# A change to a kernel

A Trainium2 kernel in Tile for eight cores. Each change is traced through the code before it is run; then its result is given, and at the end why.

## The reference

~~~python
import math
import jax, jax.numpy as jnp
from jax import lax
import numpy as np
D_MODEL = 1024
BATCH = 1
SEQ = 1024
DEPTH = 1
CHUNK = 64
N_META = 16
N_HEADS = 8
HEAD_DIM = 64
V_HEAD_DIM = 2 * HEAD_DIM
ATT_QK = N_HEADS * 2 * HEAD_DIM
ATT_V = N_HEADS * V_HEAD_DIM
CONV_CH = D_MODEL
CONV_K = 31
D_FF = 2816
FFN_CONV_K = 3
QB = 128
NEG_INF = -1e30
IN_COLS = 2 * ATT_QK + ATT_V + 2 * CONV_CH + 2 * D_MODEL
kernel_name = "hybrid_diffattn_conformer_conv_stream_block"
def _rms(x, w, eps=1e-6):
    xf = x.astype(jnp.float32)
    y = xf * lax.rsqrt(jnp.mean(xf * xf, axis=-1, keepdims=True) + eps)
    return (y * w.astype(jnp.float32)).astype(x.dtype)
def _layernorm(x, w, b, eps=1e-5):
    xf = x.astype(jnp.float32)
    mu = jnp.mean(xf, axis=-1, keepdims=True)
    xc = xf - mu
    y = xc * lax.rsqrt(jnp.mean(xc * xc, axis=-1, keepdims=True) + eps)
    return (y * w.astype(jnp.float32) + b.astype(jnp.float32)).astype(x.dtype)
def _causal_dwconv(x, w, b):
    k, c = w.shape
    y = lax.conv_general_dilated(
        x, w[:, None, :].astype(x.dtype), window_strides=(1,), padding=[(k - 1, 0)],
        dimension_numbers=('NWC', 'WIO', 'NWC'), feature_group_count=c)
    return y + b.astype(x.dtype)
def _diff_attention(q, k, v, lam, cid):
    b, lp = q.shape[0], q.shape[1]
    nblk = lp // QB
    qf = q.astype(jnp.float32) * (HEAD_DIM ** -0.5)
    kf = k.astype(jnp.float32)
    vf = v.astype(jnp.float32)
    def block(i):
        start = i * QB
        qb = lax.dynamic_slice_in_dim(qf, start, QB, axis=1)
        qc = lax.dynamic_slice_in_dim(cid, start, QB, axis=0)
        s = jnp.einsum('bqhmd,bkhmd->bhmqk', qb, kf)
        mask = cid[None, :] <= qc[:, None]
        p = jax.nn.softmax(jnp.where(mask, s, NEG_INF), axis=-1)
        a = p[:, :, 0] - lam * p[:, :, 1]
        return jnp.einsum('bhqk,bkhe->bqhe', a, vf)
    o = lax.map(block, jnp.arange(nblk))
    return jnp.moveaxis(o, 0, 1).reshape(b, lp, N_HEADS, V_HEAD_DIM)
def setup_float32(seed: int = 0) -> dict:
    key = jax.random.key(0)
    ks = jax.random.split(key, 24)
    f32 = jnp.float32
    nrm = lambda k, shape, scale: (jax.random.normal(k, shape, f32) * scale)
    gain = lambda k, shape: 1.0 + 0.05 * jax.random.normal(k, shape, f32)
    L = DEPTH
    return {
        "x": nrm(ks[0], (BATCH, SEQ, D_MODEL), 1.0),
        "meta_tokens": nrm(ks[1], (N_META, D_MODEL), 0.5),
        "norm_mix_w": gain(ks[2], (L, D_MODEL)),
        "w_in": nrm(ks[3], (L, D_MODEL, IN_COLS), D_MODEL ** -0.5),
        "lambda_q1": nrm(ks[4], (L, HEAD_DIM), 0.1),
        "lambda_k1": nrm(ks[5], (L, HEAD_DIM), 0.1),
        "lambda_q2": nrm(ks[6], (L, HEAD_DIM), 0.1),
        "lambda_k2": nrm(ks[7], (L, HEAD_DIM), 0.1),
        "subln_w": gain(ks[8], (L, V_HEAD_DIM)),
        "conv_dw_w": nrm(ks[9], (L, CONV_K, CONV_CH), CONV_K ** -0.5),
        "conv_dw_b": nrm(ks[10], (L, CONV_CH), 0.02),
        "conv_ln_w": gain(ks[11], (L, CONV_CH)),
        "conv_ln_b": nrm(ks[12], (L, CONV_CH), 0.02),
        "w_conv_out": nrm(ks[13], (L, CONV_CH, D_MODEL), CONV_CH ** -0.5),
        "w_out": nrm(ks[14], (L, D_MODEL, D_MODEL), D_MODEL ** -0.5),
        "norm_ffn_w": gain(ks[15], (L, D_MODEL)),
        "w_up": nrm(ks[16], (L, D_MODEL, 2 * D_FF), D_MODEL ** -0.5),
        "ffn_dw_w": nrm(ks[17], (L, FFN_CONV_K, 2 * D_FF), FFN_CONV_K ** -0.5),
        "ffn_dw_b": nrm(ks[18], (L, 2 * D_FF), 0.02),
        "w_down": nrm(ks[19], (L, D_FF, D_MODEL), D_FF ** -0.5),
        "norm_final_w": gain(ks[20], (D_MODEL,)),
    }
def reference_float32(x, meta_tokens, norm_mix_w, w_in, lambda_q1, lambda_k1, lambda_q2, lambda_k2,
              subln_w, conv_dw_w, conv_dw_b, conv_ln_w, conv_ln_b, w_conv_out, w_out,
              norm_ffn_w, w_up, ffn_dw_w, ffn_dw_b, w_down, norm_final_w):
    b, s, d = x.shape
    total = s + N_META
    lp = ((total + QB - 1) // QB) * QB
    meta = jnp.broadcast_to(meta_tokens[None].astype(x.dtype), (b, N_META, d))
    h = jnp.concatenate([meta, x], axis=1)
    h = jnp.pad(h, ((0, 0), (0, lp - total), (0, 0)))
    pos = jnp.arange(lp)
    cid = jnp.where(pos < N_META, 0, (pos - N_META) // CHUNK + 1)
    splits = [ATT_QK, 2 * ATT_QK, 2 * ATT_QK + ATT_V,
              2 * ATT_QK + ATT_V + 2 * CONV_CH, 2 * ATT_QK + ATT_V + 2 * CONV_CH + D_MODEL]
    for l in range(DEPTH):
        lambda_init = 0.8 - 0.6 * math.exp(-0.3 * l)
        n = _rms(h, norm_mix_w[l])
        z = n @ w_in[l]
        q, k, v, glu, g_att, g_conv = jnp.split(z, splits, axis=-1)
        lam = (jnp.exp(jnp.sum(lambda_q1[l].astype(jnp.float32) * lambda_k1[l].astype(jnp.float32)))
               - jnp.exp(jnp.sum(lambda_q2[l].astype(jnp.float32) * lambda_k2[l].astype(jnp.float32)))
               + lambda_init)
        q = q.reshape(b, lp, N_HEADS, 2, HEAD_DIM)
        k = k.reshape(b, lp, N_HEADS, 2, HEAD_DIM)
        v = v.reshape(b, lp, N_HEADS, V_HEAD_DIM)
        o = _diff_attention(q, k, v, lam, cid)
        y_att = (_rms(o, subln_w[l]) * (1.0 - lambda_init)).reshape(b, lp, ATT_V).astype(h.dtype)
        u = glu[..., :CONV_CH] * jax.nn.sigmoid(glu[..., CONV_CH:])
        u = _causal_dwconv(u, conv_dw_w[l], conv_dw_b[l])
        u = jax.nn.silu(_layernorm(u, conv_ln_w[l], conv_ln_b[l]))
        y_conv = u @ w_conv_out[l]
        m = jax.nn.sigmoid(g_att) * y_att + jax.nn.sigmoid(g_conv) * y_conv
        h = h + m @ w_out[l]
        n2 = _rms(h, norm_ffn_w[l])
        up = _causal_dwconv(n2 @ w_up[l], ffn_dw_w[l], ffn_dw_b[l])
        gate, val = jnp.split(up, 2, axis=-1)
        h = h + (jax.nn.silu(gate) * val) @ w_down[l]
    out = _rms(h, norm_final_w)
    return out[:, N_META:N_META + s]
_drawn_inputs = setup_float32
def setup_float32(seed=0):
    import zlib
    import numpy as np
    out = dict(_drawn_inputs(seed))
    spreads = {}
    factors = {'lambda_k1': 4.194,
     'lambda_q2': 4.465,
     'conv_dw_b': 4.839,
     'conv_ln_w': 2.966,
     'conv_ln_b': 8.0,
     'ffn_dw_b': 4.263,
     'subln_w': 3.628,
     'norm_ffn_w': 2.941}
    for name, (base, spread) in spreads.items():
        noise = np.random.default_rng([zlib.crc32(name.encode()), seed]).standard_normal(out[name].shape)
        drawn = base * np.exp(spread * noise) if base else spread * noise
        out[name] = __import__('jax').numpy.asarray(drawn.astype(out[name].dtype))
    for name, factor in factors.items():
        out[name] = (out[name] * factor).astype(out[name].dtype)
    return out
def setup_inputs():
    return {k: jnp.asarray(v).astype(jnp.bfloat16) for k, v in setup_float32(0).items()}
def reference(**inputs):
    out = reference_float32(**{k: v.astype(jnp.float32) for k, v in inputs.items()})
    return jax.tree.map(lambda v: v.astype(jnp.bfloat16), out)
~~~

## The kernel

This version passes the check below. Parts that the changes do not touch are left out, as marked.

~~~python
import concourse.bass as bass
import concourse.tile as tile
from concourse import mybir
from concourse.masks import make_identity
BF = mybir.dt.bfloat16
F32 = mybir.dt.float32
ACT = mybir.ActivationFunctionType
ALU = mybir.AluOpType
AX = mybir.AxisListType
GROUPS = [list(range(8))]
NP = 1040
CHUNKS = [(0, 400), (400, 784), (784, 1040)]
SEC = {"q": 0, "k": 1, "v": 2, "ga": 3, "gb": 4, "gatt": 5, "gconv": 6}
# ... lines 14 to 19 left out
def kernel(tc, ins, outs):
    nc = tc.nc
    V, S, G, T, SY = nc.vector, nc.scalar, nc.gpsimd, nc.tensor, nc.sync
    x = ins["x"]
    out = outs[0]
    pid = SY.partition_id()
    from contextlib import ExitStack
    with ExitStack() as es:
        arena = es.enter_context(tc.tile_pool(name="arena", bufs=1))
        const = es.enter_context(tc.tile_pool(name="const", bufs=1))
        work = es.enter_context(tc.tile_pool(name="work", bufs=1))
        small = es.enter_context(tc.tile_pool(name="small", bufs=4))
        att_es = ExitStack()
        dram = es.enter_context(tc.tile_pool(name="dram", bufs=1, space=bass.MemoryType.DRAM))
        rot = att_es.enter_context(tc.tile_pool(name="rot", bufs=2))
        att = att_es.enter_context(tc.tile_pool(name="att", bufs=1))
# ... lines 36 to 44 stand in the diff
        w_o = arena.tile([128, 8, 1024], BF, name="w_o", offset=16384)
        nT = arena.tile([128, 8, NP], BF, name="nT", offset=90112)
        wi = {}
        for n, s in SEC.items():
            wi[n] = arena.tile([128, 8, 128], BF, name=f"wi_{n}", offset=106752 + 2048 * s)
        XOFF = 32768
        U4OFF = 121088
        ident = const.tile([128, 128], BF, name="ident")
        make_identity(nc, ident[:])
        ones_inv = const.tile([128, 128], BF, name="ones_inv")
        V.memset(ones_inv[:], 1.0 / 1024)
        identf = const.tile([128, 128], F32, name="identf")
        V.tensor_copy(identf[:], ident[:])
        onesf = const.tile([128, 128], F32, name="onesf")
# ... lines 59 to 64 stand in the diff
            n = o.shape[0]
# ... lines 66 to 72 stand in the diff
        V.memset(vec1[:], 0.0)
        V.memset(vec2[:], 0.0)
        def rows(name, n):
            a = ins[name]
            a = a[0] if len(a.shape) == 2 else a
            return a.rearrange("(r c) -> r c", c=128)
        for j in range(8):
            xt.append(arena.tile([128, 1024], BF, name=f"x{j}", offset=XOFF + 2048 * j))
            (S if j % 2 else SY).dma_start(xt[j][:], x[0, 128 * j:128 * (j + 1), :])
            if j == 1:
                S.dma_start(vec1[0:8, :], rows("norm_mix_w", 8))
        def load_wi(n):
            src = ins["w_in"][0].rearrange("(k p) c -> p k c", p=128)
            SY.dma_start(wi[n][:], src[:, :, bass.ds(pid * 128 + SEC[n] * 1024, 128)])
        for n in ["gb", "ga", "k", "q", "v", "gconv", "gatt"]:
            load_wi(n)
        cw = const.tile([8, 4, 128], BF, name="cw")
        V.memset(cw[:], 0.0)
        wsrc = ins["conv_dw_w"][0]
        SY.dma_start(cw[0:7], wsrc[0:28, :].rearrange("(s r) c -> s r c", r=4))
        SY.dma_start(cw[7:8, 0:3], wsrc[28:31, :].rearrange("(s r) c -> s r c", r=3))
        lam4 = const.tile([128, 4, 64], BF, name="lam4")
        for q, n in enumerate(["lambda_q1", "lambda_k1", "lambda_q2", "lambda_k2"]):
            SY.dma_start(lam4[:, q, :], ins[n][0:1, :].to_broadcast([128, 64]))
        SY.dma_start(vec1[8:16, :], rows("conv_ln_w", 8))
        SY.dma_start(vec1[16:24, :], rows("conv_ln_b", 8))
        SY.dma_start(vec1[24:32, :], rows("norm_ffn_w", 8))
        SY.dma_start(vec1[32:76, :], rows("ffn_dw_b", 44))
        SY.dma_start(vec1[76:77, :], ins["conv_dw_b"][:, :])
        SY.dma_start(vec1[77:78, :], ins["subln_w"][:, :])
# ... lines 103 to 176 stand in the diff
        T.transpose(pv2[:], vec2[:], ident[:])
        V.tensor_copy(VC2[:], pv2[:, 0:88])
        lnh = const.tile([128, 16], F32, name="lnh")
        V.tensor_single_scalar(lnh[:], VC1[:, 8:24], 0.5, ALU.mult)
        subw = const.tile([128, 1], F32, name="subw")
        V.tensor_single_scalar(subw[:], VC1[:, 77:78], 0.8, ALU.mult)
        wffn = VC1[:, 24:32]
        bff = VC1[:, 32:76]
        cb = VC1[:, 76:77]
        fw = [VC1[:, 80:124], VC2[:, 0:44], VC2[:, 44:88]]
        lp = const.tile([128, 2, 64], F32, name="lp")
        V.tensor_tensor(lp[:], lam4[:, 0::2, :], lam4[:, 1::2, :], ALU.mult)
        ls = const.tile([128, 2], F32, name="ls")
        V.tensor_reduce(ls[:], lp[:], AX.X, ALU.add)
        le = const.tile([128, 2], F32, name="le")
        S.activation(le[:], ls[:], ACT.Exp)
        nlam = const.tile([128, 1], F32, name="nlam")
        V.tensor_scalar(nlam[:], le[:, 1:2], le[:, 0:1], -0.2, ALU.subtract, ALU.add)
        cw4 = const.tile([128, 4, 8], F32, name="cw4")
        pc = psf([128, 4, 8], BF, "pc")
        cwg = const.tile([8, 4, 4, 32], BF, name="cwg")
        V.tensor_copy(cwg[:], cw[:].rearrange("s r (g c) -> s g r c", g=4))
        for g in range(4):
            T.transpose(pc[:, g, :], cwg[:, g].rearrange("s r c -> s (r c)"), ident[0:8, 0:8])
        V.tensor_single_scalar(cw4[:], pc[:], 0.5, ALU.mult)
        m32 = const.tile([128, 32], BF, name="m32")
        V.tensor_copy(m32[0:32], ident[0:32, 0:32])
        for r in range(1, 4):
            V.tensor_copy(m32[32 * r:32 * r + 32], ident[32 * r:32 * r + 32, 32 * r:32 * r + 32])
        WC = const.tile([128, 32, 32], BF, name="WC")
        G.tensor_tensor(WC[:], m32[:].unsqueeze(1).to_broadcast([128, 32, 32]),
                        cw4[:].rearrange("p g s -> p (g s)").unsqueeze(2).to_broadcast([128, 32, 32]), ALU.mult)
        def windows(dst, c):
            t0, t1 = CHUNKS[c]
            lo = max(t0, 16)
            s0 = (lo - 16) // 128
            n = (t1 - lo) // 128
# ... lines 214 to 326 stand in the diff
                for g in range(4):
                    T.matmul(p[32 * g:32 * g + 32, 0:n], WC[:, g * 8 + s, :], U4[:, g, t0 + 4 * s:t0 + 4 * s + n],
                             start=(s == 0), stop=(s == 7), tile_position=(0, 32 * g))
            dst, off = windows(S1[:, :, 0, :], c)
# ... lines 331 to 343 stand in the diff
            tc.add_manual_dep(d.ins, w_in_flight[-3 if len(w_in_flight) > 2 else 0].ins.name,
                              mybir.DependencyInfo(mybir.DependencyClass.Sync, mybir.DependencyReason.DATA),
                              reason="pace")
            w_in_flight.append(d)
        for w, n in ((w_co, "w_conv_out"), (w_o, "w_out")):
            src = ins[n][0].rearrange("(k p) c -> p k c", p=128)
            for k in range(0, 8, 2):
                load_w(w[:, k:k + 2, :], src[:, k:k + 2, :])
        wu_src = ins["w_up"][0].rearrange("(k p) c -> p k c", p=128)
        wu = {}
        for b in range(11):
            for h in range(2):
                idx = 2 * b + h
                off = 32768 + 4096 * idx if idx < 14 else 90112 + 4096 * (idx - 14)
                wu[b, h] = arena.tile([128, 8, 256], BF, name=f"wu{idx}", offset=off)
# ... lines 359 to 361 left out
        for b in range(11):
            load_wu(b)
        b8 = lambda a: a.unsqueeze(1).to_broadcast([128, 8, 130])
        def tstat(p, c, src):
            for o, lo in ((0, 2), (1, 0)):
                for k in range(8):
                    T.matmul(p[:, c + o:c + o + 1], src[:, k, lo:lo + 128], ones_inv[:, 0:1], start=(k == 0), stop=(k == 7))
        def spread(p, col):
            L = work.tile([128, 128], F32, name="L")
            V.tensor_scalar(L[:], onesf[:], col[:, 0:1], None, ALU.mult)
            L2 = work.tile([2, 128], F32, name="L2")
# ... lines 373 to 425 stand in the diff
                    x[0].rearrange("(s t) d -> s t d", t=128)[0:7, 126:128, :])
        xl = work.tile([128, 1024], BF, name="xl", tag="xl")
        xh = work.tile([2, 1024], BF, name="xh")
# ... lines 429 to 447 stand in the diff
        hsq = work.tile([128, 8, 130], BF, name="hsq", tag="usq")
        hw = work.tile([128, 8, 130], F32, name="hw", tag="R1")
        def post_o(j, n, p):
            V.scalar_tensor_tensor(h2[:, j:j + n, :], p, 0.5, xT[:, j:j + n, :], ALU.mult, ALU.add)
            S.activation(hsq[:, j:j + n, :], h2[:, j:j + n, :], ACT.Square)
            V.tensor_tensor(hw[:, j:j + n, :], h2[:, j:j + n, :], wffn[:, j:j + n].unsqueeze(2).to_broadcast([128, n, 130]),
                            ALU.mult)
        dmajor(w_o, mT, post_o)
        pms = psf([128, 2], F32, "pms")
        tstat(pms, 0, hsq)
        r2 = work.tile([128, 2], F32, name="r2")
        V.tensor_single_scalar(r2[:], pms[:], 1e-6, ALU.add)
        for a in range(2):
            G.tensor_tensor(r2[:, a:a + 1], r2[:, a:a + 1], mhalf[:], ALU.pow)
        pr2 = psf([128, 130], F32, "pr2")
        spread(pr2, r2)
        n2 = work.tile([128, 8, 130], BF, name="n2", tag="thz")
        for k in (0, 4):
            V.tensor_tensor(n2[:, k:k + 4, :], hw[:, k:k + 4, :], pr2[:].unsqueeze(1).to_broadcast([128, 4, 130]), ALU.mult)
        hb = work.tile([128, 8, 128], BF, name="hb", tag="m2")
        S.copy(hb[:], h2[:, :, 2:130])
        psum_es.close()
        att_es.close()
        rot = es.enter_context(tc.tile_pool(name="ffn", bufs=2, reuse_waits="tile"))
        wd_src = ins["w_down"][0].rearrange("(i p) c -> p i c", p=128)
        wd = []
        for b in range(11):
            off = 122880 + 4096 * b if b < 3 else 4096 * (b - 3)
            t = arena.tile([128, 2, 1024], BF, name=f"wd{b}", offset=off)
            wd.append(t)
            SY.dma_start(t[:], wd_src[:, 2 * b:2 * b + 2, :])
        wf = const.tile([128, 1024], BF, name="wf")
        SY.dma_start(wf[:], ins["norm_final_w"][:].unsqueeze(0).to_broadcast([128, 1024]))
        with tc.tile_pool(name="pa", bufs=1, space=bass.MemoryType.PSUM) as pa, \
                tc.tile_pool(name="pu", bufs=6, space=bass.MemoryType.PSUM) as pu:
            acc = pa.tile([128, 1024], F32, name="acc")
            for i in range(22):
# ... lines 485 to 487 left out
                for h in range(2):
                    for k in range(8):
                        T.matmul(p[:, h, :], wu[b, h][:, k, o:o + 128], n2[:, k, :], start=(k == 0), stop=(k == 7))
                for h in range(2):
                    ci = 22 * h + i
                    g0 = rot.tile([128, 128], F32, name=f"g0{h}")
                    S.activation(g0[:], p[:, h, 2:130], ACT.Identity, bias=bff[:, ci:ci + 1], scale=fw[2][:, ci:ci + 1])
                    g1 = rot.tile([128, 128], F32, name=f"g1{h}")
                    V.scalar_tensor_tensor(g1[:], p[:, h, 1:129], fw[1][:, ci:ci + 1], g0[:], ALU.mult, ALU.add)
                    g2 = rot.tile([128, 128], F32, name=f"g2{h}")
                    V.scalar_tensor_tensor(g2[:], p[:, h, 0:128], fw[0][:, ci:ci + 1], g1[:], ALU.mult, ALU.add)
                    res.append(g2)
                sg = rot.tile([128, 128], F32, name="sg")
                S.activation(sg[:], res[0][:], ACT.Silu)
                aT = rot.tile([128, 128], BF, name="aT")
                G.tensor_tensor(aT[:], sg[:], res[1][:], ALU.mult)
                for h in range(2):
                    T.matmul(acc[:, 512 * h:512 * h + 512], aT[:], wd[i // 2][:, i % 2, 512 * h:512 * h + 512],
                             start=(i == 0), stop=False, skip_group_check=True)
                if i == 1:
                    for j in range(8):
                        T.matmul(acc[:, 128 * j:128 * j + 128], hb[:, j, :], ident[:], start=False, stop=False,
                                 skip_group_check=True)
# ... lines 511 to 515 left out
            fin = work.tile([128, 1024], BF, name="fin", tag="xl")
            V.scalar_tensor_tensor(fin[:], acc[:], frs[:], wf[:], ALU.mult, ALU.mult)
        fall = arena.tile([128, 8, 1024], BF, name="fall", offset=90112)
        with tc.collective(replica_groups=GROUPS, shared_outs=[fall[:]], sems=1) as cc:
            inc = cc.remote_dma_broadcast_einops(fall[:], fin[:], remote_sem=cc.sems[0], repeat="R p f -> S p R f")
            cc.wait_inc(cc.sems[0], inc, acquire=[fall[:]])
# ... lines 522 to 524 left out
~~~

## The check

Each version is built for the chip and then run in the instruction-level simulator with its race detector on. The run must end, and the outputs must be finite and agree with the reference within bounds. A version can fail by a data race, a semaphore race, a deadlock, NaN or inf, wrong values, a read of memory that it has not written, or a refusal by the build. The simulator fills memory that was never written with NaN and refuses most reads of bytes that still belong to an earlier tile. Tile gives a tile its slot at its first write; tiles of one tag take their slots in the order in which the code first writes them, while other ready work may be reordered; a deadlock over slots is found when the kernel is built. The race detector takes semaphore waits and drains, with what follows from them, as order. Queue order serves between TensorE's matmuls and transposes, except in the row-tile case below; on another engine it does not order a compute instruction's write after an earlier compute instruction's read, whatever the distance. It also counts as data races, when nothing orders them, two engines on one PSUM bank and 32-partition quadrant, reads included; two matmuls from different row tiles of one tiling mode into one bank and quadrant; and two Pool instructions in which different Q7 cores both read or both write the same 16 partitions, the cores being counted from each operand's start partition. A wait on an engine's compute instruction covers its earlier compute instructions. Most reads of SBUF or PSUM bytes last written under another tensor's name are refused, padding included.

## Change 1, to the kernel above

~~~diff
--- before.py
+++ after.py
@@ -36,9 +36,12 @@
         psum_es = ExitStack()
         pb = psum_es.enter_context(tc.tile_pool(name="pb", bufs=2, space=bass.MemoryType.PSUM))
         pa_ = psum_es.enter_context(tc.tile_pool(name="pa_", bufs=2, space=bass.MemoryType.PSUM))
-        pf_ = psum_es.enter_context(tc.tile_pool(name="pf_", bufs=2, space=bass.MemoryType.PSUM))
+        po_ = psum_es.enter_context(tc.tile_pool(name="po_", bufs=1, space=bass.MemoryType.PSUM))
+        pf_ = psum_es.enter_context(tc.tile_pool(name="pf_", bufs=1, space=bass.MemoryType.PSUM))
         def psa(shape, dt, name):
             return pa_.tile(shape, dt, name=name, tag="a")
+        def pso(shape, dt, name):
+            return po_.tile(shape, dt, name=name, tag="o")
         def psf(shape, dt, name):
             return pf_.tile(shape, dt, name=name, tag="f")
         w_co = arena.tile([128, 8, 1024], BF, name="w_co", offset=0)
@@ -59,6 +62,8 @@
         V.memset(onesf[:], 1.0)
         eps6 = const.tile([128, 1], F32, name="eps6")
         V.memset(eps6[:], 1e-6)
+        warm = const.tile([128, 1], F32, name="warm")
+        S.activation(warm[:], eps6[:], ACT.Tanh)
         mhalf = const.tile([128, 1], F32, name="mhalf")
         V.memset(mhalf[:], -0.5)
         def rpow(o, i, eps):
@@ -66,7 +71,7 @@
             G.tensor_single_scalar(o, i, eps, ALU.add)
             G.tensor_tensor(o, o, mhalf[:n], ALU.pow)
         xt = []
-        xm = rot.tile([16, 1024], BF, name="xm", tag="xn")
+        xm = arena.tile([16, 1024], BF, name="xm", offset=49152)
         SY.dma_start(xm[:], ins["meta_tokens"][:, :])
         vec1 = const.tile([128, 128], BF, name="vec1")
         vec2 = const.tile([128, 128], BF, name="vec2")
@@ -103,74 +108,105 @@
         SY.dma_start(vec1[80:124, :], ins["ffn_dw_w"][0, 0].rearrange("(r c) -> r c", c=128))
         SY.dma_start(vec2[0:44, :], ins["ffn_dw_w"][0, 1].rearrange("(r c) -> r c", c=128))
         last_vec = SY.dma_start(vec2[44:88, :], ins["ffn_dw_w"][0, 2].rearrange("(r c) -> r c", c=128))
+        man = tc.manual_schedule(engines={mybir.EngineType.PE, mybir.EngineType.Activation, mybir.EngineType.DVE})
+        man.__enter__()
         VC1 = const.tile([128, 128], F32, name="VC1")
         VC2 = const.tile([128, 88], F32, name="VC2")
         wmix = const.tile([128, 8], F32, name="wmix")
-        def norm_T(xtile, n, p0):
+        upad = arena.tile([128, 1072], BF, name="upad", offset=129664)
+        S1 = work.tile([128, 8, 2, 130], BF, name="S1")
+        S2 = work.tile([128, 8, 130], BF, name="S2")
+        kT = att.tile([128, NP], BF, name="kT")
+        qT = att.tile([128, NP], BF, name="qT")
+        sa = att.tile([128, NP], BF, name="sa")
+        vx = att.tile([128, 9, 128], BF, name="vx")
+        V.memset(upad[:, 0:30], 0.0)
+        V.memset(upad[:, 1070:1072], 0.0)
+        def norm_A(xtile, n):
             sq = rot.tile([128, 1024], BF, name="sqj", tag="at")
             ss = small.tile([128, 1], F32, name="ss")
             S.activation(sq[:n], xtile[:n], ACT.Square, scale=1.0 / 32, accum_out=ss[:n])
             rs = small.tile([128, 1], F32, name="rs")
             rpow(rs[:n], ss[:n], 1e-6)
-            dg = small.tile([128, 128], BF, name="dg")
-            V.tensor_scalar(dg[:n, :n], ident[:n, :n], rs[:n], None, ALU.mult)
-            pt = pb.tile([128, 8, 128], F32, name="pt", tag="s")
+            return rs
+        def norm_B(xtile, n, p0, rs):
+            xn = rot.tile([128, 1024], BF, name="xn")
+            V.tensor_scalar(xn[:n], xtile[:n], rs[:n], None, ALU.mult)
+            pt = pb.tile([128, 8, 128], BF, name="pt", tag="s")
             for k in range(8):
-                T.matmul(pt[:, k, :n], xtile[:n, 128 * k:128 * (k + 1)], dg[:n, :n], start=True, stop=True)
-            V.tensor_tensor(nT[:, :, p0:p0 + n], pt[:, :, :n], wmix[:].unsqueeze(2).to_broadcast([128, 8, n]), ALU.mult)
-        pv = psa([128, 8], BF, "pv")
-        T.transpose(pv[:], vec1[0:8, :], ident[0:8, 0:8])
-        V.tensor_copy(wmix[:], pv[:])
-        upad = arena.tile([128, 1072], BF, name="upad", offset=129664)
-        V.memset(upad[:, 0:30], 0.0)
-        V.memset(upad[:, 1070:1072], 0.0)
+                T.transpose(pt[:, k, :n], xn[:n, 128 * k:128 * (k + 1)], ident[:n, :n])
+            V.tensor_copy(nT[:, :, p0:p0 + n], pt[:, :, :n])
+        def scale_wi(n):
+            if n == "gb":
+                for k in range(8):
+                    S.mul(wi[n][:, k, :], wi[n][:, k, :], wmix[:, k:k + 1])
+            else:
+                G.tensor_tensor(wi[n][:], wi[n][:], wmix[:].unsqueeze(2).to_broadcast([128, 8, 128]), ALU.mult)
+        PS = [psa, psf, psa, pso]
         alt = [0]
-        def proj(n, c):
-            t0, t1 = CHUNKS[c]
+        def pbank(name):
             alt[0] += 1
-            p = (psa if alt[0] % 2 else psf)([128, 512], F32, f"pj_{n}{c}")
+            return PS[alt[0] % 4]([128, 512], F32, name)
+        def proj(n, c, mk=pbank):
+            t0, t1 = CHUNKS[c]
+            p = mk(f"pj_{n}{c}") if mk is pbank else mk([128, 512], F32, f"pj_{n}{c}")
             for k in range(8):
                 T.matmul(p[:, 0:t1 - t0], wi[n][:, k, :], nT[:, k, t0:t1], start=(k == 0), stop=(k == 7))
             return p[:, 0:t1 - t0]
-        def glu(c):
-            t0, t1 = CHUNKS[c]
-            pbb = proj("gb", c)
+        ths = {}
+        def do_gb(c):
+            t0, t1 = CHUNKS[c]
             th = rot.tile([128, 400], BF, name="thb")
-            S.activation(th[:, 0:t1 - t0], pbb, ACT.Tanh, scale=0.5)
-            pa = proj("ga", c)
-            V.scalar_tensor_tensor(upad[:, 30 + t0:30 + t1], th[:, 0:t1 - t0], 1.0, pa, ALU.add, ALU.mult)
-        norm_T(xt[0], 128, 16)
-        norm_T(xm, 16, 0)
-        for j in range(1, 8):
-            norm_T(xt[j], 128, 16 + 128 * j)
-            if j in (2, 5, 7):
-                glu({2: 0, 5: 1, 7: 2}[j])
+            S.activation(th[:, 0:t1 - t0], proj("gb", c), ACT.Tanh, scale=0.5)
+            ths[c] = th
+        def do_ga(c):
+            t0, t1 = CHUNKS[c]
+            V.scalar_tensor_tensor(upad[:, 30 + t0:30 + t1], ths[c][:, 0:t1 - t0], 1.0, proj("ga", c), ALU.add, ALU.mult)
+        def do_k(c):
+            t0, t1 = CHUNKS[c]
+            V.tensor_copy(kT[:, t0:t1], proj("k", c))
+        def do_q(c):
+            t0, t1 = CHUNKS[c]
+            S.activation(qT[:, t0:t1], proj("q", c), ACT.Copy, scale=0.125)
+        xtl = [(xt[0], 128, 16), (xm, 16, 0)] + [(xt[j], 128, 16 + 128 * j) for j in range(1, 8)]
+        pvm = psf([128, 8], BF, "pvm")
+        rss = [norm_A(xtl[0][0], xtl[0][1])]
+        T.transpose(pvm[:], vec1[0:8, :], ident[0:8, 0:8])
+        V.tensor_copy(wmix[:], pvm[:])
+        after = {3: [(do_gb, 0)], 4: [(do_ga, 0)], 5: [(do_k, 0)], 6: [(do_q, 0), (do_gb, 1)], 7: [(do_ga, 1)]}
+        for a in range(9):
+            if a + 1 < 9:
+                rss.append(norm_A(xtl[a + 1][0], xtl[a + 1][1]))
+            if a == 2:
+                scale_wi("gb")
+                scale_wi("ga")
+            if a == 3:
+                scale_wi("k")
+            norm_B(*xtl[a], rss[a])
+            for f, c in after.get(a, []):
+                f(c)
+        for n in ("q", "v", "gatt", "gconv"):
+            scale_wi(n)
         U4 = arena.tile([128, 4, 1068], BF, name="U4", offset=U4OFF)
-        last_u4 = None
-        for g in range(4):
-            for r in range(4):
-                o, i = U4[32 * r:32 * r + 32, g, :], upad[32 * g:32 * g + 32, r:r + 1068]
-                if r < 2:
-                    V.tensor_copy(o, i)
-                else:
-                    last_u4 = SY.dma_start(o, i)
-        S1 = work.tile([128, 8, 2, 130], BF, name="S1")
-        S2 = work.tile([128, 8, 130], BF, name="S2")
-        kT = att.tile([128, NP], BF, name="kT")
-        qT = att.tile([128, NP], BF, name="qT")
-        for c, (t0, t1) in enumerate(CHUNKS):
-            V.tensor_copy(kT[:, t0:t1], proj("k", c))
-        for c, (t0, t1) in enumerate(CHUNKS):
-            S.activation(qT[:, t0:t1], proj("q", c), ACT.Copy, scale=0.125)
-        vx = att.tile([128, 9, 128], BF, name="vx")
-        for g, kts in enumerate([[0, 1, 2, 3], [4, 5, 6, 7], [8]]):
-            p = (psa if g % 2 else psf)([128, 4, 128], F32, f"pv_{g}")
-            for a, kt in enumerate(kts):
-                p0 = 16 + 128 * kt if kt < 8 else 0
-                for k in range(8):
-                    T.matmul(p[:, a, :], nT[:, k, p0:p0 + 128], wi["v"][:, k, :], start=(k == 0), stop=(k == 7))
-            V.tensor_copy(vx[:, kts[0]:kts[-1] + 1, :], p[:, 0:len(kts), :])
-        pv1 = psf([128, 128], BF, "pv1")
+        fence = [None]
+        def build_u4(rs):
+            for g in range(4):
+                for r in rs:
+                    o, i = U4[32 * r:32 * r + 32, g, :], upad[32 * g:32 * g + 32, r:r + 1068]
+                    if r < 2:
+                        V.tensor_copy(o, i)
+                    else:
+                        fence[0] = SY.dma_start(o, i)
+        do_gb(2)
+        do_ga(2)
+        build_u4([2, 3])
+        do_k(1)
+        do_q(1)
+        do_k(2)
+        do_q(2)
+        build_u4([0, 1])
+        last_u4 = fence[0]
+        pv1 = psa([128, 128], BF, "pv1")
         T.transpose(pv1[:], vec1[:], ident[:])
         V.tensor_copy(VC1[:], pv1[:])
         pv2 = psf([128, 128], BF, "pv2")
@@ -214,113 +250,26 @@
             return dst[:, s0:s0 + n, 2:130], lo - t0
         def v3(p, off, n):
             return p[:, off:off + 128 * n].rearrange("p (n f) -> p n f", f=128)
-        maskq = const.tile([128, 128], BF, name="maskq")
-        maskk = const.tile([128, 64], BF, name="maskk")
-        G.memset(maskq[:], 0.0)
-        for m in range(2):
-            G.memset(maskq[64 * m:64 * m + 1, 0:64], -1e30)
-        G.memset(maskk[:], 1.0)
-        P = []
-        for m in range(2):
-            for a in range(2):
-                t = att.tile([128, 1152], BF, name=f"P{m}{a}")
-                P.append(t)
-        def attend(i):
-            if i < 0:
-                nq, q0, nk = 16, 0, 0
-            else:
-                nq, q0, nk = 128, 16 + 128 * i, 128 * (i + 1)
-            n = nk + 16
-            buf = i % 2
-            split = n > 1024
-            sps = [pb.tile([128, 1024], F32, name=f"s{m}", tag="s") for m in range(2)]
-            mt = [psa([128, 16], F32, f"smeta{m}") for m in range(2)] if split else None
-            nmx = small.tile([128, 2], F32, name="nmx")
-            l2 = small.tile([128, 2], F32, name="l2")
-            rl = small.tile([128, 2], F32, name="rl")
-            pieces = []
-            for k0 in range(0, nk, 512):
-                pieces.append((k0, min(512, nk - k0)))
-            for m in range(2):
-                G.memset(P[2 * m + buf][:nq, n:nk + 128], 0.0)
-            for (k0, kn) in pieces:
-                for m in range(2):
-                    mm = slice(64 * m, 64 * m + 64)
-                    last = k0 + kn == nk
-                    T.matmul(sps[m][:nq, k0:k0 + kn], qT[mm, q0:q0 + nq], kT[mm, 16 + k0:16 + k0 + kn],
-                             start=True, stop=not last, skip_group_check=True)
-            for m in range(2):
-                mm = slice(64 * m, 64 * m + 64)
-                if nk:
-                    T.matmul(sps[m][:nq, nk - 64:nk], maskq[mm, :], maskk[mm, :], start=False, stop=True,
-                             skip_group_check=True)
-                dst = mt[m][:nq, :] if split else sps[m][:nq, nk:nk + 16]
-                T.matmul(dst, qT[mm, q0:q0 + nq], kT[mm, 0:16], start=True, stop=True, skip_group_check=True)
-            for m in range(2):
-                Pm = P[2 * m + buf]
-                nn = nk if split else n
-                V.tensor_reduce(nmx[:nq, m:m + 1], sps[m][:nq, 0:nn], AX.X, ALU.max, negate=True)
-            if split:
-                nm2 = small.tile([128, 2], F32, name="nm2")
-                for m in range(2):
-                    V.tensor_reduce(nm2[:nq, m:m + 1], mt[m][:nq], AX.X, ALU.max, negate=True)
-                V.tensor_tensor(nmx[:nq], nmx[:nq], nm2[:nq], ALU.min)
-                l3 = small.tile([128, 2], F32, name="l3")
-            for m in range(2):
-                Pm = P[2 * m + buf]
-                nn = nk if split else n
-                S.activation(Pm[:nq, 0:nn], sps[m][:nq, 0:nn], ACT.Exp, bias=nmx[:nq, m:m + 1],
-                             accum_out=l2[:nq, m:m + 1])
-                if split:
-                    S.activation(Pm[:nq, nk:nk + 16], mt[m][:nq, :], ACT.Exp, bias=nmx[:nq, m:m + 1],
-                                 accum_out=l3[:nq, m:m + 1])
-            if split:
-                V.tensor_tensor(l2[:nq], l2[:nq], l3[:nq], ALU.add)
-            V.reciprocal(rl[:nq], l2[:nq])
-            D0 = rot.tile([128, 128], BF, name="D0")
-            D1 = rot.tile([128, 128], BF, name="D1")
-            V.tensor_scalar(D0[:nq, :nq], ident[:nq, :nq], rl[:nq, 0:1], None, ALU.mult)
-            V.tensor_scalar(D1[:nq, :nq], ident[:nq, :nq], rl[:nq, 1:2], nlam[:nq], ALU.mult, ALU.mult)
-            nt = (i + 1) + 1
-            ATs = rot.tile([128, 9, 128], BF, name="ATs", tag="at")
-            for g0 in range(0, nt, 4):
-                gn = min(4, nt - g0)
-                pat = psa([128, 4, 128], F32, "pat")
-                for a in range(gn):
-                    kt = g0 + a
-                    T.matmul(pat[:, a, :nq], P[buf][:nq, 128 * kt:128 * kt + 128], D0[:nq, :nq], start=True, stop=False)
-                    T.matmul(pat[:, a, :nq], P[2 + buf][:nq, 128 * kt:128 * kt + 128], D1[:nq, :nq], start=False, stop=True)
-                (S.copy if (g0 // 4) % 2 else V.tensor_copy)(ATs[:, g0:g0 + gn, :nq], pat[:, 0:gn, :nq])
-            po = psa([128, 128], F32, "po")
-            for kt in range(nt):
-                vt = kt if kt < nt - 1 else 8
-                T.matmul(po[:nq, :], ATs[:, kt, :nq], vx[:, vt, :], start=(kt == 0), stop=(kt == nt - 1))
-            osq = rot.tile([128, 128], F32, name="osq")
-            oss = small.tile([128, 1], F32, name="oss")
-            S.activation(osq[:nq], po[:nq, :], ACT.Square, scale=128 ** -0.5, accum_out=oss[:nq])
-            ors = small.tile([128, 1], F32, name="ors")
-            rpow(ors[:nq], oss[:nq], 1e-6)
-            on = rot.tile([128, 128], BF, name="on")
-            V.tensor_scalar(on[:nq], po[:nq, :], ors[:nq], None, ALU.mult)
-            pot = psa([128, 128], BF, "pot")
-            T.transpose(pot[:, :nq], on[:nq, :], ident[:nq, :nq])
-            if i < 0:
-                V.scalar_tensor_tensor(S2[:, 0, 0:2], pot[:, 14:16], subw[:], sa[:, 14:16], ALU.mult, ALU.mult)
-            else:
-                V.scalar_tensor_tensor(S2[:, i, 2:130], pot[:], subw[:], sa[:, q0:q0 + 128], ALU.mult, ALU.mult)
-        sa = att.tile([128, NP], BF, name="sa")
-        for c, (t0, t1) in enumerate(CHUNKS):
-            S.activation(sa[:, t0:t1], proj("gatt", c), ACT.Tanh, scale=0.5)
-        V.tensor_single_scalar(sa[:], sa[:], 1.0, ALU.add)
-        attend(7)
-        for c, (t0, t1) in enumerate(CHUNKS):
-            p = proj("gconv", c)
+        def do_v(g, mk):
+            kts = [[0, 1, 2, 3], [4, 5, 6, 7], [8]][g]
+            p = mk([128, 4, 128], F32, f"pv_{g}")
+            for a, kt in enumerate(kts):
+                p0 = 16 + 128 * kt if kt < 8 else 0
+                for k in range(8):
+                    T.matmul(p[:, a, :], nT[:, k, p0:p0 + 128], wi["v"][:, k, :], start=(k == 0), stop=(k == 7))
+            (S.copy if g == 1 else V.tensor_copy)(vx[:, kts[0]:kts[-1] + 1, :], p[:, 0:len(kts), :])
+        def do_gatt(c):
+            t0, t1 = CHUNKS[c]
+            S.activation(sa[:, t0:t1], proj("gatt", c, psf), ACT.Tanh, scale=0.5)
+            G.tensor_single_scalar(sa[:, t0:t1], sa[:, t0:t1], 1.0, ALU.add)
+        def do_gconv(c):
+            p = proj("gconv", c, psf)
             dst, off = windows(S1[:, :, 1, :], c)
             S.activation(dst, v3(p, off, dst.shape[1]), ACT.Tanh, scale=0.5)
             if c == 0:
                 S.activation(S1[:, 0, 1, 0:2], p[:, 14:16], ACT.Tanh, scale=0.5)
-        V.tensor_copy(S1[:, 1:8, 1, 0:2], S1[:, 0:7, 1, 128:130])
-        for c, (t0, t1) in enumerate(CHUNKS):
+        def do_conv(c):
+            t0, t1 = CHUNKS[c]
             n = t1 - t0
             p = psf([128, 512], F32, f"cv{c}")
             for s in range(8):
@@ -331,13 +280,118 @@
             S.activation(dst, v3(p, off, dst.shape[1]), ACT.Identity, bias=cb)
             if c == 0:
                 S.activation(S1[:, 0, 0, 0:2], p[:, 14:16], ACT.Identity, bias=cb)
-        V.tensor_copy(S1[:, 1:8, 0, 0:2], S1[:, 0:7, 0, 128:130])
         R1 = work.tile([128, 8, 2, 130], BF, name="R1", tag="R1")
-        with tc.collective(replica_groups=GROUPS, shared_outs=[R1[:]], sems=1) as cc:
-            inc = cc.remote_dma_broadcast_einops(
-                R1[:].rearrange("p r a f -> p r (a f)"), S1[:].rearrange("p r a f -> p r (a f)"),
-                remote_sem=cc.sems[0], rearrange="R p S f -> S p R f")
-            cc.wait_inc(cc.sems[0], inc, acquire=[R1[:]])
+        def ex1():
+            G.tensor_copy(S1[:, 1:8, 0, 0:2], S1[:, 0:7, 0, 128:130])
+            G.tensor_copy(S1[:, 1:8, 1, 0:2], S1[:, 0:7, 1, 128:130])
+            with tc.collective(replica_groups=GROUPS, shared_outs=[R1[:]], sems=1) as cc:
+                inc = cc.remote_dma_broadcast_einops(
+                    R1[:].rearrange("p r a f -> p r (a f)"), S1[:].rearrange("p r a f -> p r (a f)"),
+                    remote_sem=cc.sems[0], rearrange="R p S f -> S p R f")
+                cc.wait_inc(cc.sems[0], inc, acquire=[R1[:]])
+        maskq = const.tile([128, 128], BF, name="maskq")
+        maskk = const.tile([128, 64], BF, name="maskk")
+        G.memset(maskq[:], 0.0)
+        for m in range(2):
+            G.memset(maskq[64 * m:64 * m + 1, 0:64], -1e30)
+        G.memset(maskk[:], 1.0)
+        P = [att.tile([128, 1152], BF, name=f"P{a}") for a in range(4)]
+        OB = pso([128, 512], F32, "OB")
+        OBb = OB[:].bitcast(BF)
+        class Tl:
+            def __init__(self, n, i):
+                self.i, self.buf = i, n % 2
+                self.nq, self.q0, self.nk = (16, 0, 0) if i < 0 else (128, 16 + 128 * i, 128 * (i + 1))
+                self.n = self.nk + 16
+                self.split = self.n > 1024
+                self.nt = i + 2
+                self.nmx = small.tile([128, 2], F32, name="nmx")
+                self.l2 = small.tile([128, 2], F32, name="l2")
+                self.cc = small.tile([128, 1], F32, name="cc")
+                self.e0 = small.tile([128, 1], F32, name="e0")
+                self.D1 = rot.tile([128, 128], BF, name="D1")
+                self.ATs = rot.tile([128, 9, 128], BF, name="ATs", tag="at")
+                self.oss = small.tile([128, 1], F32, name="oss")
+                self.ors = small.tile([128, 1], F32, name="ors")
+                self.po = OB[:, 128 * self.buf:128 * self.buf + 128]
+                self.pot = OBb[:, 512 + 128 * self.buf:640 + 128 * self.buf]
+                self.sp = {}
+            def mt(self, m):
+                return OB[:, 400 + 16 * m:416 + 16 * m]
+            def S(self, m):
+                nq, q0, nk = self.nq, self.q0, self.nk
+                mm = slice(64 * m, 64 * m + 64)
+                sp = self.sp[m] = pb.tile([128, 1024], F32, name=f"s{m}", tag="s")
+                G.memset(P[2 * m + self.buf][:nq, self.n:nk + 128], 0.0)
+                for k0 in range(0, nk, 512):
+                    kn = min(512, nk - k0)
+                    T.matmul(sp[:nq, k0:k0 + kn], qT[mm, q0:q0 + nq], kT[mm, 16 + k0:16 + k0 + kn],
+                             start=True, stop=k0 + kn < nk, skip_group_check=True)
+                if nk:
+                    T.matmul(sp[:nq, nk - 64:nk], maskq[mm, :], maskk[mm, :], start=False, stop=True,
+                             skip_group_check=True)
+                dst = self.mt(m)[:nq] if self.split else sp[:nq, nk:nk + 16]
+                T.matmul(dst, qT[mm, q0:q0 + nq], kT[mm, 0:16], start=True, stop=True, skip_group_check=True)
+            def mx(self, m):
+                nq = self.nq
+                nn = self.nk if self.split else self.n
+                V.tensor_reduce(self.nmx[:nq, m:m + 1], self.sp[m][:nq, 0:nn], AX.X, ALU.max, negate=True)
+                if self.split:
+                    nm2 = small.tile([128, 1], F32, name="nm2")
+                    V.tensor_reduce(nm2[:], self.mt(m), AX.X, ALU.max, negate=True)
+                    V.tensor_tensor(self.nmx[:, m:m + 1], self.nmx[:, m:m + 1], nm2[:], ALU.min)
+            def ex(self, m):
+                nq = self.nq
+                Pm = P[2 * m + self.buf]
+                nn = self.nk if self.split else self.n
+                S.activation(Pm[:nq, 0:nn], self.sp[m][:nq, 0:nn], ACT.Exp, bias=self.nmx[:nq, m:m + 1],
+                             accum_out=self.l2[:nq, m:m + 1])
+                if self.split:
+                    l3 = small.tile([128, 1], F32, name="l3")
+                    S.activation(Pm[:nq, nn:nn + 16], self.mt(m), ACT.Exp, bias=self.nmx[:nq, m:m + 1],
+                                 accum_out=l3[:nq])
+                    V.tensor_tensor(self.l2[:nq, m:m + 1], self.l2[:nq, m:m + 1], l3[:nq], ALU.add)
+            def c0(self):
+                nq = self.nq
+                V.tensor_tensor(self.cc[:nq], self.l2[:nq, 0:1], nlam[:nq], ALU.mult)
+                G.tensor_scalar(self.e0[:nq], self.l2[:nq, 0:1], self.l2[:nq, 0:1], 1e-6, ALU.mult, ALU.mult)
+            def d1(self):
+                nq = self.nq
+                rl = small.tile([128, 1], F32, name="rl")
+                V.reciprocal(rl[:nq], self.l2[:nq, 1:2])
+                V.tensor_scalar(self.D1[:nq, :nq], ident[:nq, :nq], self.cc[:nq], rl[:nq], ALU.mult, ALU.mult)
+            def AT(self, g0, eng):
+                nq = self.nq
+                gn = min(4, self.nt - g0)
+                if gn <= 0:
+                    return
+                pat = psa([128, 4, 128], F32, "pat")
+                for a in range(gn):
+                    ks = slice(128 * (g0 + a), 128 * (g0 + a) + 128)
+                    T.matmul(pat[:, a, :nq], P[self.buf][:nq, ks], ident[:nq, :nq], start=True, stop=False)
+                    T.matmul(pat[:, a, :nq], P[2 + self.buf][:nq, ks], self.D1[:nq, :nq], start=False, stop=True)
+                eng(self.ATs[:, g0:g0 + gn, :nq], pat[:, 0:gn, :nq])
+            def AV(self):
+                nq, nt = self.nq, self.nt
+                for kt in range(nt):
+                    T.matmul(self.po[:nq, :], self.ATs[:, kt, :nq], vx[:, kt if kt < nt - 1 else 8, :],
+                             start=(kt == 0), stop=(kt == nt - 1), skip_group_check=True)
+            def sq(self):
+                nq = self.nq
+                osq = rot.tile([128, 128], F32, name="osq")
+                S.activation(osq[:nq], self.po[:nq], ACT.Square, scale=128 ** -0.5, accum_out=self.oss[:nq])
+                G.tensor_tensor(self.ors[:nq], self.oss[:nq], self.e0[:nq], ALU.add)
+                G.tensor_tensor(self.ors[:nq], self.ors[:nq], mhalf[:nq], ALU.pow)
+            def fin(self):
+                nq, i = self.nq, self.i
+                on = rot.tile([128, 128], BF, name="on")
+                V.tensor_scalar(on[:nq], self.po[:nq], self.ors[:nq], None, ALU.mult)
+                T.transpose(self.pot[:, :nq], on[:nq, :], ident[:nq, :nq])
+                if i < 0:
+                    V.scalar_tensor_tensor(S2[:, 0, 0:2], self.pot[:, 14:16], subw[:], sa[:, 14:16], ALU.mult, ALU.mult)
+                else:
+                    V.scalar_tensor_tensor(S2[:, i, 2:130], self.pot, subw[:], sa[:, self.q0:self.q0 + 128],
+                                           ALU.mult, ALU.mult)
         w_in_flight = [last_u4, last_vec]
         def load_w(dst, src):
             d = SY.dma_start(dst, src)
@@ -373,53 +427,52 @@
             V.tensor_scalar(L2[:], onesf[0:2, :], col[0:2, 1:2], None, ALU.mult)
             T.matmul(p[:, 2:130], L[:], identf[:], start=True, stop=True)
             T.matmul(p[:, 0:2], L2[:], identf[0:2, 0:2], start=True, stop=True)
-        def ln_branch():
-            usq = work.tile([128, 8, 130], BF, name="usq", tag="usq")
+        usq = work.tile([128, 8, 130], BF, name="usq", tag="usq")
+        z = work.tile([128, 8, 130], F32, name="z", tag="z")
+        thz = work.tile([128, 8, 130], BF, name="thz", tag="thz")
+        st = work.tile([128, 4], F32, name="st")
+        var = work.tile([128, 2], F32, name="var")
+        prs = work.tile([128, 2, 130], F32, name="prs")
+        def ln1():
             S.activation(usq[:], R1[:, :, 0, :], ACT.Square)
+        def ln2():
             pst = psf([128, 4], F32, "pst")
             tstat(pst, 0, R1[:, :, 0, :])
             tstat(pst, 2, usq)
-            st = work.tile([128, 4], F32, name="st")
             V.tensor_copy(st[:], pst[:])
-            var = work.tile([128, 2], F32, name="var")
             V.tensor_tensor(var[:], st[:, 0:2], st[:, 0:2], ALU.mult)
             V.tensor_tensor(var[:], st[:, 2:4], var[:], ALU.subtract)
             V.tensor_scalar(var[:], var[:], 0.0, 1e-5, ALU.max, ALU.add)
             for a in range(2):
                 G.tensor_tensor(var[:, a:a + 1], var[:, a:a + 1], mhalf[:], ALU.pow)
+        def ln3():
             V.tensor_tensor(st[:, 0:2], st[:, 0:2], var[:], ALU.mult)
             pr = psf([128, 2, 130], F32, "pr")
             spread(pr[:, 0, :], var)
             spread(pr[:, 1, :], st)
-            z = work.tile([128, 8, 130], F32, name="z", tag="z")
-            V.tensor_tensor(z[:], R1[:, :, 0, :], b8(pr[:, 0, :]), ALU.mult)
-            V.tensor_tensor(z[:], z[:], b8(pr[:, 1, :]), ALU.subtract)
-            thz = work.tile([128, 8, 130], BF, name="thz", tag="thz")
+            S.copy(prs[:], pr[:])
+        def ln4():
+            V.tensor_tensor(z[:], R1[:, :, 0, :], b8(prs[:, 0, :]), ALU.mult)
+        def ln5():
+            V.tensor_tensor(z[:], z[:], b8(prs[:, 1, :]), ALU.subtract)
             for k in range(8):
-                V.tensor_scalar(z[:, k, :], z[:, k, :], lnh[:, k:k + 1], lnh[:, 8 + k:9 + k], ALU.mult, ALU.add)
+                S.activation(z[:, k, :], z[:, k, :], ACT.Identity, scale=lnh[:, k:k + 1], bias=lnh[:, 8 + k:9 + k])
             S.activation(thz[:], z[:], ACT.Tanh)
+        def ln6():
             V.scalar_tensor_tensor(usq[:], thz[:], 1.0, z[:], ALU.add, ALU.mult)
-            return usq
         m2 = work.tile([128, 8, 130], BF, name="m2", tag="m2")
         def dmajor(w, rhs, post):
             for n, j0 in enumerate((0, 3, 6)):
                 jn = min(3, 8 - j0)
-                p = psf([128, 3, 130], F32, "dm")
+                p = (psa if n % 2 else psf)([128, 3, 130], F32, "dm")
                 for a in range(jn):
                     for k in range(8):
                         T.matmul(p[:, a, :], w[:, k, 128 * (j0 + a):128 * (j0 + a + 1)], rhs[:, k, :],
                                  start=(k == 0), stop=(k == 7))
                 post(j0, jn, p[:, 0:jn, :])
         def conv_out():
-            zz = ln_branch()
-            dmajor(w_co, zz, lambda j, n, p: V.scalar_tensor_tensor(
+            dmajor(w_co, usq, lambda j, n, p: V.scalar_tensor_tensor(
                 m2[:, j:j + n, :], R1[:, j:j + n, 1, :], 1.0, p, ALU.add, ALU.mult))
-        attend(6)
-        attend(5)
-        attend(4)
-        conv_out()
-        for i in (3, 2, 1, 0, -1):
-            attend(i)
         hh = dram.tile([16, 1024], BF, name="hh")
         G.dma_start(hh[0:2, :], ins["meta_tokens"][14:16, :])
         G.dma_start(hh[2:16, :].rearrange("(s t) d -> s t d", t=2),
@@ -429,19 +482,74 @@
         SY.dma_start(xl[:], x[0, bass.ds(pid * 128, 128), :])
         SY.dma_start(xh[:], hh[bass.ds(pid * 2, 2), :])
         xT = work.tile([128, 8, 130], BF, name="xT")
-        pt = psf([128, 8, 128], BF, "ptl")
-        for k in range(8):
-            T.transpose(pt[:, k, :], xl[:, 128 * k:128 * (k + 1)], ident[:])
-        S.copy(xT[:, :, 2:130], pt[:])
-        pt2 = psf([128, 8, 2], BF, "ptl2")
-        for k in range(8):
-            T.transpose(pt2[:, k, :], xh[:, 128 * k:128 * (k + 1)], ident[0:2, 0:2])
-        S.copy(xT[:, :, 0:2], pt2[:])
+        def local_x():
+            pt = psf([128, 8, 128], BF, "ptl")
+            for k in range(8):
+                T.transpose(pt[:, k, :], xl[:, 128 * k:128 * (k + 1)], ident[:])
+            S.copy(xT[:, :, 2:130], pt[:])
+            pt2 = psf([128, 8, 2], BF, "ptl2")
+            for k in range(8):
+                T.transpose(pt2[:, k, :], xh[:, 128 * k:128 * (k + 1)], ident[0:2, 0:2])
+            S.copy(xT[:, :, 0:2], pt2[:])
+        vcp, scp = V.tensor_copy, S.copy
+        order = [7, 6, 5, 4, 3, 2, 1, 0, -1]
+        fill = [
+            [lambda: do_gatt(0), lambda: do_gatt(1), lambda: do_gatt(2)],
+            [lambda: do_conv(0), lambda: do_conv(1), lambda: do_conv(2)],
+            [lambda: do_gconv(0), lambda: do_gconv(1), lambda: do_gconv(2)],
+            [ex1, local_x],
+            [],
+            [ln1, ln2],
+            [ln3, ln4],
+            [ln5, ln6],
+            [],
+        ]
+        cur = Tl(0, order[0])
+        cur.S(0)
+        cur.mx(0)
+        cur.S(1)
+        cur.ex(0)
+        do_v(0, psa)
+        cur.mx(1)
+        cur.ex(1)
+        do_v(1, psf)
+        do_v(2, psa)
+        prev = None
+        for n in range(9):
+            f = list(fill[n])
+            nxt = Tl(n + 1, order[n + 1]) if n < 8 else None
+            fl = lambda: f.pop(0)() if f else None
+            cur.c0()
+            if nxt:
+                nxt.S(0)
+                nxt.mx(0)
+            cur.d1()
+            fl()
+            if nxt:
+                nxt.S(1)
+                nxt.ex(0)
+            cur.AT(0, vcp)
+            if nxt:
+                nxt.mx(1)
+            cur.AT(4, scp)
+            cur.AT(8, vcp)
+            if prev:
+                prev.fin()
+            fl()
+            cur.AV()
+            if nxt:
+                nxt.ex(1)
+            cur.sq()
+            fl()
+            prev, cur = cur, nxt
+        prev.fin()
         V.tensor_copy(S2[:, 1:8, 0:2], S2[:, 0:7, 128:130])
         R2 = work.tile([128, 8, 130], BF, name="R2")
         with tc.collective(replica_groups=GROUPS, shared_outs=[R2[:]], sems=1) as cc:
             inc = cc.remote_dma_broadcast_einops(R2[:], S2[:], remote_sem=cc.sems[0], rearrange="R p S f -> S p R f")
             cc.wait_inc(cc.sems[0], inc, acquire=[R2[:]])
+        conv_out()
+        man.__exit__(None, None, None)
         mT = work.tile([128, 8, 130], BF, name="mT")
         V.tensor_tensor(mT[:], m2[:], R2[:], ALU.add)
         h2 = work.tile([128, 8, 130], F32, name="h2", tag="z")
~~~

### Trace

1. The hunks in order.
   - PSUM pools: `pf_` drops to one buffer and `po_` (tag "o") is added.
   - `warm` is one extra Tanh. `xm` moves to arena offset 49152.
   - Norm: `man` pins PE, ACT and DVE to code order. `norm_T` becomes `norm_A`/`norm_B` with bf16 transposes, and `wmix` moves out of `nT` into `wi` through `scale_wi`.
   - Projections are interleaved by `after`, and U4 is built in two calls.
   - `attend` becomes class `Tl`, with `po`, `pot` and `mt` inside one bank, `OB`.
   - v, gatt, gconv and conv become functions called from `fill`. The layer norm is cut into `ln1`..`ln6` with the new tile `prs`.
   - A main loop over nine tiles pipelines the attention. `conv_out` follows the second exchange.

2. PSUM space. `pb` holds 2 x [128,1024] F32, which is 4 banks. `pa_` has 2, `po_` 1 and `pf_` 1, for 8 of 8. The bf16 `pt` is 2048 B, one bank inside a two-bank slot. In SBUF, `prs` adds 1040 B, while `dg` (4 x 256 B) and `D0` (2 x 256 B) leave, so growth is small or negative.

3. Does `xm` at 49152 collide? `xt[7]` ends at 32768 + 8*2048 = 49152, and `xm` ends at 51200. The later user is `wu4` at 49152, which must wait for `xm`'s readers, as other `wu` tiles wait for `xt`. This closes.

4. Is `nT` complete before each chunk? Positions: a=0 writes 16..144, a=1 writes 0..16, a=2 writes 144..272, a=3 writes 272..400. `do_gb(0)` after a=3 reads 0..400: written. a=6 writes 656..784, and `do_gb(1)` after it reads up to 784. a=8 ends at 1040, before `do_gb(2)`. This closes for `nT`.

5. Is each weight scaled before its projection? `nT` is now copied plain by `V.tensor_copy(nT[:, :, p0:p0 + n], pt[:, :, :n])`, so every projection needs a scaled `wi`.
   - a=2: `scale_wi("gb")` and `scale_wi("ga")`, before uses at 3 and 4.
   - a=3: `scale_wi("k")`, before `do_k(0)` at 5.
   - q: the entry is `6: [(do_q, 0), (do_gb, 1)]`, so `do_q(0)` is written inside the loop at a=6. The only scaling of q is `for n in ("q", "v", "gatt", "gconv"): scale_wi(n)`, after the loop ends at a=8.

   In code order, then, `proj("q", 0)` reads the raw `wi["q"]`, and the Pool multiply is a later write to the same tile. The dependency kept is write-after-read: the multiply waits for those matmuls. No schedule can move it ahead of them. `do_q(1)` and `do_q(2)` come after it and are right.

6. How large is the error? `qT[:, 0:400]` lacks `norm_mix_w`, which is drawn as 1 + 0.05*normal. It is not among the enlarged factors. For 384 of the 1024 real positions, on every head, q is off by about 5 percent of its size. Scores q·k/8 have spread near 1, so each score moves by about 0.05 and each softmax weight by about 5 percent, independently per key. The head output is a sum of nearly independent values, so its relative error is also about 5 percent. `_rms` with `subln_w` restores the head to size about 0.8*3.6, which makes the attention part one of the largest in h. That gives roughly 3 to 4 percent in h for those rows, and a similar or larger share after the gated FFN. bf16 rounding alone gives well below that. The exact bound is not printed.

7. `load_wu` is called before the main loop, while `do_v`, `do_gatt` and `do_gconv` read `nT` and `wi` in the main loop. Can `wu14` at 90112 overwrite `nT`? A tile takes its place at its first write, once the earlier tile is released after its last accessor, so those DMAs wait. Do they block something the readers need? The last reader of `nT`, `do_gconv(2)`, runs at n=2, and conv's reads of U4 run at n=1. `xl` and `xh` on the same queue are first needed by `local_x` at n=3, so even a stalled SY queue closes no cycle. The body of `load_wu` is left out; its printed call does not change this.

8. Slots under the pinned order. At n, `nxt.S(0)` takes a "s" slot after `cur.ex(0)`; `nxt.S(1)` takes the other after `cur.ex(1)` of the previous trip. First trip: `pt` slots are free after their copies. Last trip: `nxt` is None. In the main loop the "f" slot holds one tile at a time, each read before the next write in code order: gatt, conv, gconv, `ptl`, `ptl2`, `pst`, `pr`. "at" has two slots, and `ATs` is last read in `AV` before the tile two trips later writes. `OB` is first written after the last `pbank` tile on "o". No cycle.

9. `OB` has po in bytes 0..1023, pot in 1024..1535 and mt in 1600..1727. The Trainium skill's PSUM page says a `first_mm` clears the bank's written bits. `AV` issues all `nt` matmuls consecutively on PE, so no other start falls inside its group. Accesses of two different engines to one bank within one tensor are serialised by dependencies. `mt` is used by i=7 only.

10. Scaling in attention: P is unnormalised, D1 carries l0*nlam/l1, and `e0` = l0²*1e-6 goes under the root, so l0 cancels after the norm. For i=-1, memset 16:128 covers the unused columns and `pot` has 16 columns, of which 14:16 are read. Zero padding and `vx[:, 8]` agree.

11. New Pool operands (`S1` copies, `sa`, `wi`, `e0`) are all in SBUF and start at partition 0. `prs` is written by `S.copy(prs[:], pr[:])` before `ln4` and `ln5` read it. `S` inside a method still means the scalar engine, since a class name is not in method scope.

12. The other places close. What remains is step 5, certain on every schedule: finite values, with q for the first 400 positions unscaled. The forecast is wrong values; the doubt is whether the bound lets a few percent on about a third of the rows pass.

Verdict before the run: it gives wrong values (chance of passing: 25 in 100).

### Result

The version gave wrong values.

~~~text
AssertionError: relative error 3.629922e-02 > 2e-2
assert 0.036299221840787876 < 0.02
~~~

## Trying a fix

Step 5 found it: `do_q(0)`, written at a=6, reads `wi["q"]` before `scale_wi("q")`, so `qT[:, 0:400]` lacks `wmix`. That explains relative error 3.629922e-02 against 2e-2, within step 6's estimate. Scaling must precede a=6 and happen once; a=4 leaves two trips of slack.

~~~diff
--- before.py
+++ after.py
@@ -183,8 +183,10 @@
             if a == 3:
                 scale_wi("k")
+            if a == 4:
+                scale_wi("q")
             norm_B(*xtl[a], rss[a])
             for f, c in after.get(a, []):
                 f(c)
-        for n in ("q", "v", "gatt", "gconv"):
+        for n in ("v", "gatt", "gconv"):
             scale_wi(n)
         U4 = arena.tile([128, 4, 1068], BF, name="U4", offset=U4OFF)
~~~

All three q projections now read weights multiplied once by `wmix`, and v, gatt and gconv are still scaled before their uses. The same Pool multiply only moves earlier: no tile, byte or slot is added, and it waits only for the q load and `wmix`. The remaining doubt is rounding from scaled bf16 weights, or a smaller value fault hidden below the first error. Chance of passing: 92 in 100.

The patched version passed the check.

The run confirms that the wrong values came from the late q scaling; the patched version was not run on a chip. The patch cures the fault and keeps the change; it gives up only the late place of q's multiply. The forecast's "waits only for the q load and `wmix`" holds for data alone: the multiply also takes its turn in Pool's queue, among the `rpow` calls. No other printed projection precedes its scaling.

## Why change 1 failed

Tile takes dependencies from the order in which the code writes instructions. A multiply in place that is written after the matmuls reading the same tile waits for them and cannot serve them. Before the change, `norm_T` put `wmix` into `nT` itself, so every projection had the gain wherever it was written. A chip would compute the same wrong q, since the order is fixed in the program.

The trace in hindsight. Step 5 decided it. Step 6's 3 to 4 percent in h is of the size that the message reports. It is an estimate for the affected rows, though, and the message does not say over which elements its relative error is taken, so the two figures agree in size only.

Step 6 holds in "384 of the 1024 real positions, on every head": `load_wi` takes 128 columns at `pid * 128`, one head per core. All eight cores do the same, so all heads are affected and the count stands: 400 - 16 = 384.

Steps 1 and 7 misplace v. Step 1 is false in "v, gatt, gconv and conv become functions called from `fill`", and step 7 is false where it puts `do_v` in the main loop: the three `do_v` calls are written before `for n in range(9)`, and `fill` holds none of them. Step 7's conclusion stands, since those reads still come after the `load_wu` calls and before `do_gconv(2)`, the last reader of `nT`.

The result settles the open bound: it is 2e-2. Step 7 rested partly on the left-out body of `load_wu`; the patched version shares that code and passed.

To carry over. When a gain is folded from the activations into weights scaled in place, check for every weight that the scaling is written before its first matmul, including projections pulled early into a loop by a table.
